# A change to a kernel

A Trainium2 kernel in Tile for eight cores. Each change is traced through the code before it is run; then its result is given, and at the end why.

## The inputs

From the reference program:

~~~python
D_MODEL = 1024
BATCH = 1
SEQ = 512
DEPTH = 1
HEAD_DIM = 64
DIL_GROUPS = ((128, 1), (512, 4), (2048, 16))
N_DIL_GROUPS = 3
HEADS_PER_GROUP = 8
DIL_WIDTH = N_DIL_GROUPS * HEADS_PER_GROUP * HEAD_DIM
DIL_OUT = HEADS_PER_GROUP * HEAD_DIM
DIFF_HEADS = D_MODEL // (2 * HEAD_DIM)
DIFF_QK = DIFF_HEADS * 2 * HEAD_DIM
DIFF_V = DIFF_HEADS * 2 * HEAD_DIM
BLK = 128
NUM_BUCKETS = 32
MAX_DISTANCE = 2048
N_BIAS_HEADS = N_DIL_GROUPS * HEADS_PER_GROUP + DIFF_HEADS
IN_WIDTH = 3 * DIL_WIDTH + 2 * DIFF_QK + DIFF_V + 2 * D_MODEL
PEER_HEADS = 8
PEER_DQ = 256
PEER_DK = PEER_DQ // 2
N_KEYS = 128
N_EXPERTS = N_KEYS * N_KEYS
PEER_TOPK = 16
PEER_CHUNK = 128
NORM_EPS = 1e-6
SUBLN_EPS = 1e-5
NEG_INF = -1e30
kernel_name = 'hybrid_dilated_diff_peer_block'
_drawn_inputs = setup_float32
def setup_float32(seed: int = 0) -> dict:
    key = jax.random.key(0)
    ks = jax.random.split(key, 21)
    f32 = jnp.float32
    def nrm(k, shape, std):
        return jax.random.normal(k, shape, f32) * std
    x = nrm(ks[0], (BATCH, SEQ, D_MODEL), 1.0)
    c = nrm(ks[1], (BATCH, D_MODEL), 1.0)
    w_ada = nrm(ks[2], (DEPTH, D_MODEL, 6 * D_MODEL), 0.5 * D_MODEL ** -0.5)
    b_ada = nrm(ks[3], (DEPTH, 6 * D_MODEL), 0.02)
    norm1_g = 1.0 + nrm(ks[4], (DEPTH, D_MODEL), 0.02)
    norm2_g = 1.0 + nrm(ks[5], (DEPTH, D_MODEL), 0.02)
    w_in = nrm(ks[6], (DEPTH, D_MODEL, IN_WIDTH), D_MODEL ** -0.5)
    w_proj_a = nrm(ks[7], (DEPTH, DIL_OUT, D_MODEL), DIL_OUT ** -0.5)
    w_proj_b = nrm(ks[8], (DEPTH, DIFF_V, D_MODEL), DIFF_V ** -0.5)
    w_out = nrm(ks[9], (DEPTH, D_MODEL, D_MODEL), D_MODEL ** -0.5)
    lam_q1 = nrm(ks[10], (DEPTH, HEAD_DIM), 0.1)
    lam_k1 = nrm(ks[11], (DEPTH, HEAD_DIM), 0.1)
    lam_q2 = nrm(ks[12], (DEPTH, HEAD_DIM), 0.1)
    lam_k2 = nrm(ks[13], (DEPTH, HEAD_DIM), 0.1)
    subln_g = 1.0 + nrm(ks[14], (DEPTH, 2 * HEAD_DIM), 0.02)
    rel_bias = nrm(ks[15], (NUM_BUCKETS, N_BIAS_HEADS), 0.5)
    peer_wq = nrm(ks[16], (DEPTH, D_MODEL, PEER_HEADS * PEER_DQ), D_MODEL ** -0.5)
    peer_subkeys = nrm(ks[17], (DEPTH, 2, N_KEYS, PEER_DK), PEER_DK ** -0.5)
    peer_u = nrm(ks[18], (DEPTH, N_EXPERTS, D_MODEL), D_MODEL ** -0.5)
    peer_v = nrm(ks[19], (DEPTH, N_EXPERTS, D_MODEL), PEER_HEADS ** -0.5)
    final_g = 1.0 + nrm(ks[20], (D_MODEL,), 0.02)
    return {'x': x, 'c': c, 'w_ada': w_ada, 'b_ada': b_ada, 'norm1_g': norm1_g, 'norm2_g': norm2_g,
            'w_in': w_in, 'w_proj_a': w_proj_a, 'w_proj_b': w_proj_b, 'w_out': w_out,
            'lam_q1': lam_q1, 'lam_k1': lam_k1, 'lam_q2': lam_q2, 'lam_k2': lam_k2, 'subln_g': subln_g,
            'rel_bias': rel_bias, 'peer_wq': peer_wq, 'peer_subkeys': peer_subkeys,
            'peer_u': peer_u, 'peer_v': peer_v, 'final_g': final_g}
def setup_float32(seed=0):
    import zlib
    import numpy as np
    out = dict(_drawn_inputs(seed))
    spreads = {}
    factors = {'b_ada': 3.475,
     'norm1_g': 8.0,
     'norm2_g': 23.494,
     'lam_q1': 200.0,
     'lam_q2': 41.864,
     'lam_k2': 22.992,
     'subln_g': 24.827,
     'final_g': 23.102}
    for name, (base, spread) in spreads.items():
        noise = np.random.default_rng([zlib.crc32(name.encode()), seed]).standard_normal(out[name].shape)
        drawn = base * np.exp(spread * noise) if base else spread * noise
        out[name] = __import__('jax').numpy.asarray(drawn.astype(out[name].dtype))
    for name, factor in factors.items():
        out[name] = (out[name] * factor).astype(out[name].dtype)
    return out
def setup_inputs():
    return {k: jnp.asarray(v).astype(jnp.bfloat16) for k, v in setup_float32(0).items()}
~~~

## The kernel

This version passes the check below. Parts that the changes do not touch are left out, as marked.

~~~python
import math
import ml_dtypes
import numpy as np
import concourse.bass as bass
from concourse import mybir
BF = mybir.dt.bfloat16
HF = mybir.dt.float16
F32 = mybir.dt.float32
U32 = mybir.dt.uint32
ACT = mybir.ActivationFunctionType
ALU = mybir.AluOpType
AX = mybir.AxisListType
GROUPS = [list(range(8))]
N_BUCKETS = 32
MASK_ROW = 32
def input_shard_spec():
    allc = ("core_a", "core_b", "hbm")
    return {
        "w_ada": (None, None, allc),
        "b_ada": (None, allc),
        "peer_u": (None, allc, None),
        "peer_v": (None, allc, None),
    }
def _bucket(dist):
    d = np.maximum(dist, 0)
    ratio = np.log(np.maximum(d, 1).astype(np.float32) / np.float32(16)).astype(np.float32) / np.float32(math.log(128.0))
    large = np.minimum(16 + (ratio * np.float32(16)).astype(np.int32), 31)
    return np.where(d < 16, d, large)
def _bias_onehot():
    cols = []
    d = 511 - np.arange(639)
# ... lines 32 to 42 left out
def kernel(tc, ins, outs):
    nc = tc.nc
    x, c, w_in = ins["x"], ins["c"], ins["w_in"]
    out = outs[0]
    sp = nc.sync.partition_id()
    acp = nc.scalar.partition_id()
    oh_np = _bias_onehot()
    NB = oh_np.shape[1]
# ... lines 51 to 56 left out
    iota_dram = nc.inline_tensor(np.tile(np.arange(128, dtype=np.float32)[None], (128, 1)), name="iota128")
    scr = nc.dram_tensor("bias_scr", [4, NB], BF)
    with (
        tc.sbuf_pool(name="glob", bufs=1) as gp,
        tc.psum_pool(name="ps", bufs=1) as pp,
    ):
        def ps(shape=(128, 512), dt=F32, tag="big"):
            return pp.tile(list(shape), dt, name=tag, tag=tag, bufs={"big": 3, "S": 2, "pt": 2, "o": 1}[tag])
        eyes = gp.tile([128, 384], BF, name="eyes")
        eyeh = gp.tile([128, 128], HF, name="eyeh")
        eyef = gp.tile([128, 128], F32, name="eyef")
        iot = gp.tile([128, 128], F32, name="iot")
        ones = gp.tile([128, 128], BF, name="ones")
        uT = gp.tile([128, 8, 2048], BF, name="uT", tag="uT")
        wsh = gp.tile([128, 8, 256], HF, name="wsh")
        wsl = gp.tile([128, 8, 256], BF, name="wsl")
        mod_all = gp.tile([128, 8, 6], F32, name="mod_all")
        x2T = gp.tile([128, 8, 64], F32, name="x2T")
        n2g = gp.tile([128, 8], BF, name="n2g")
        fg = gp.tile([128, 8], BF, name="fg")
        A2 = gp.tile([128, 8], F32, name="A2")
        skT = gp.tile([128, 2, 128], BF, name="skT")
        xhat = gp.tile([128, 2, 8, 4, 64], HF, name="xhat")
# ... lines 80 to 84 left out
        with tc.sbuf_pool(name="ph1", bufs=1) as p1:
            csb = p1.tile([128, 8], BF, name="csb")
            nc.sync.dma_start(out=csb[:], in_=c[0].rearrange("(b p) -> p b", p=128))
            nc.gpsimd.dma_start(out=eyes[:], in_=eye_dram[:, :])
            xnat = p1.tile([128, 4, 1024], BF, name="xnat", tag="xnat")
            for n in range(4):
                (nc.scalar, nc.sync)[n % 2].dma_start(out=xnat[:, n], in_=x[0][128 * n:128 * n + 128, :])
            wada = p1.tile([128, 8, 768], BF, name="wada", tag="wo")
            wav = ins["w_ada"][0].rearrange("(b p) n -> p b n", p=128)
            for hh in range(2):
                (nc.scalar, nc.sync)[hh].dma_start(out=wada[:, 4 * hh:4 * hh + 4], in_=wav[:, 4 * hh:4 * hh + 4])
            bada = p1.tile([128, 6], BF, name="bada")
            nc.gpsimd.dma_start(out=bada[:], in_=ins["b_ada"][0].rearrange("(b p) -> p b", p=128))
            n1g = p1.tile([128, 8], BF, name="n1g")
            nc.gpsimd.dma_start(out=n1g[:], in_=ins["norm1_g"][0].rearrange("(b p) -> p b", p=128))
            ohs = p1.tile([33, NB], BF, name="ohs")
            nc.gpsimd.dma_start(out=ohs[:], in_=oh_dram[:, :])
            relb = p1.tile([33, 4], BF, name="relb")
            relc = p1.tile([33, 4], BF, name="relc")
            nc.vector.memset(relb[:], -1e30)
            nc.sync.dma_start(
                out=relb[0:32, :].unsqueeze(2),
                in_=ins["rel_bias"][:, :].rearrange("b (g h) -> b g h", g=4)[:, :, bass.ds(sp, 1)],
            )
            wA = p1.tile([128, 8, 9, 64], BF, name="wA")
            wD = p1.tile([128, 8, 3, 128], BF, name="wD")
            wg = p1.tile([128, 8, 2, 128], BF, name="wg")
            wAv = w_in[0][:, 0:4608].rearrange("(b p) (e c) -> p b e c", p=128, e=9)
            wDv = w_in[0][:, 4608:7680].rearrange("(b p) (e c) -> p b e c", p=128, e=3)
            wgv = w_in[0][:, 7680:9728].rearrange("(b p) (g n) -> p b g n", p=128, g=2)
            for e in range(3):
                nc.sync.dma_start(out=wD[:, :, e, :], in_=wDv[:, :, e, bass.ds(sp * 128, 128)])
            VE, AE = mybir.EngineType.DVE, mybir.EngineType.Activation
            with tc.manual_schedule(engines={VE, AE}):
                th = p1.tile([128, 8], F32, name="th")
                cond = p1.tile([128, 8], F32, name="cond")
                ch = p1.tile([128, 8, 2], BF, name="ch")
                ssq = p1.tile([128, 4], F32, name="ssq")
                rn = p1.tile([128, 4], F32, name="rn")
                mhalf = p1.tile([128, 4], F32, name="mhalf")
                permf = p1.tile([128, 128], F32, name="permf")
                nc.vector.memset(mhalf[:], -0.5)
                nc.vector.memset(ones[:], 1.0)
                nc.scalar.activation(th[:], csb[:], ACT.Tanh, scale=0.5)
                nc.vector.scalar_tensor_tensor(cond[:], th[:], 1.0, csb[:], op0=ALU.add, op1=ALU.mult)
                nc.vector.tensor_scalar(cond[:], cond[:], 0.5, None, op0=ALU.mult)
                nc.vector.tensor_copy(ch[:, :, 0], cond[:])
                nc.vector.tensor_tensor(ch[:, :, 1], cond[:], ch[:, :, 0], op=ALU.subtract)
                for n in range(4):
                    if n % 2:
                        junk = p1.tile([128, 1024], BF, name="junk", tag="t2", bufs=1)
                        nc.scalar.activation(junk[:], xnat[:, n, :], ACT.Square, accum_out=ssq[:, n:n + 1])
                    else:
                        junkv = p1.tile([128, 1024], BF, name="junkv", tag="t1", bufs=1)
                        nc.vector.scalar_tensor_tensor(junkv[:], xnat[:, n, :], 1.0, xnat[:, n, :], op0=ALU.mult, op1=ALU.mult, accum_out=ssq[:, n:n + 1])
                nc.vector.tensor_scalar(ssq[:], ssq[:], 1.0 / 1024, 1e-6, op0=ALU.mult, op1=ALU.add)
                nc.gpsimd.tensor_tensor(rn[:], ssq[:], mhalf[:], op=ALU.pow)
                nc.vector.tensor_copy(permf[:], perm_b)
                nc.vector.tensor_copy(eyef[:], ident)
                nc.vector.tensor_copy(eyeh[:], ident)
                rexp = p1.tile([128, 4, 128], F32, name="rexp", tag="t1", bufs=1)
                nc.vector.tensor_copy(rexp[:], rn[:].unsqueeze(2).to_broadcast([128, 4, 128]))
                pts = []
                for db in range(8):
                    pt = ps(tag=("S", "pt", "S", "pt", "big", "big", "S", "pt")[db])
                    for n in range(4):
                        nc.tensor.matmul(pt[:, 128 * n:128 * n + 128], lhsT=xnat[:, n, 128 * db:128 * db + 128], rhs=perm_b, start=True, stop=True)
                    pts.append(pt)
                prb = ps(tag="big")
                for n in range(4):
                    nc.tensor.matmul(prb[:, 128 * n:128 * n + 128], lhsT=rexp[:, n, :], rhs=permf[:], start=True, stop=True)
                pm = ps((128, 6, 2), tag="o")
                for b in range(6):
                    for k in range(8):
                        nc.tensor.matmul(pm[:, b, :], lhsT=wada[:, k, 128 * b:128 * b + 128], rhs=ch[:, k, :], start=(k == 0), stop=(k == 7))
                modc = p1.tile([128, 6], F32, name="modc")
                xown = p1.tile([128, 8, 64], BF, name="xown")
                xr = p1.tile([128, 8, 512], F32, name="xr", tag="xr")
                rbc = p1.tile([128, 512], F32, name="rbc", tag="t3")
                nc.scalar.copy(rbc[:], prb[:])
                for db in range(8):
                    nc.scalar.copy(xown[:, db, :], pts[db][:, bass.ds(acp * 64, 64)])
                    nc.vector.tensor_tensor(xr[:, db, :], pts[db][:], rbc[:], op=ALU.mult)
                    if db == 1:
                        nc.vector.tensor_reduce(modc[:], pm[:], axis=AX.X, op=ALU.add)
                        nc.vector.tensor_tensor(modc[:], modc[:], bada[:], op=ALU.add)
                        nc.vector.tensor_copy(wA[0:1, 0, :, 0:1], modc[0:1, 0:1].unsqueeze(2).to_broadcast([1, 9, 1]))
                        nc.vector.tensor_copy(wg[0:1, 0, :, 0:1], modc[0:1, 0:1].unsqueeze(2).to_broadcast([1, 2, 1]))
                with tc.collective(replica_groups=GROUPS, shared_outs=[mod_all[:]], sems=1) as cc:
                    cc.remote_dma_broadcast_einops(mod_all[:], modc[:], remote_sem=cc.sems[0], repeat="R p f -> S p R f")
                    cc.wait_inc(cc.sems[0], 16, acquire=[mod_all[:]])
                nc.vector.tensor_scalar(relc[:], relb[:], 8.0, None, op0=ALU.mult)
                bvec = p1.tile([4, NB], BF, name="bvec")
                for k in range(3):
                    w = min(512, NB - 512 * k)
                    pt = ps(tag="o")
                    nc.tensor.matmul(pt[0:4, 0:w], lhsT=relc[:], rhs=ohs[:, 512 * k:512 * k + w], start=True, stop=True)
                    nc.scalar.copy(bvec[:, 512 * k:512 * k + w], pt[0:4, 0:w])
                nc.sync.dma_start(out=scr[:, :], in_=bvec[:])
                for s_, e in enumerate((0, 1, 3, 4, 2, 5, 6, 7, 8)):
                    nc.sync.dma_start(out=wA[:, :, s_, :], in_=wAv[:, :, e, bass.ds(sp * 64, 64)])
                Td = p1.tile([128, 512], BF, name="Td")
                T0 = p1.tile([128, 256], BF, name="T0")
                T1 = p1.tile([128, 128], BF, name="T1")
                T2 = p1.tile([128, 128], BF, name="T2")
                nc.sync.dma_start(out=Td[:], in_=bass.AP(scr, 3 * NB, [[1, 128], [1, 512]]))
                nc.sync.dma_start(out=T0[:], in_=bass.AP(scr, 639, [[1, 128], [1, 256]]))
                nc.sync.dma_start(out=T1[:], in_=bass.AP(scr, NB + 1022, [[1, 32], [0, 4], [1, 128]]))
                nc.sync.dma_start(out=T2[:], in_=bass.AP(scr, 2 * NB + 1181, [[1, 32], [0, 4], [1, 128]]))
                for gi in range(2):
                    nc.sync.dma_start(out=wg[:, :, gi, :], in_=wgv[:, :, gi, bass.ds(sp * 128, 128)])
                A1 = p1.tile([128, 8], F32, name="A1")
                nc.vector.scalar_tensor_tensor(A1[:], sc1, 1.0, n1g[:], op0=ALU.add, op1=ALU.mult)
                hh_ = p1.tile([128, 8, 512], HF, name="hh")
                hl_ = p1.tile([128, 8, 512], BF, name="hl")
                for db in range(8):
                    t = p1.tile([128, 512], F32, name="ht", tag="ht", bufs=2)
                    nc.scalar.activation(hh_[:, db, :], xr[:, db, :], ACT.Identity, bias=sh1[:, db:db + 1], scale=A1[:, db:db + 1])
                    nc.vector.tensor_scalar(t[:], xr[:, db, :], A1[:, db:db + 1], sh1[:, db:db + 1], op0=ALU.mult, op1=ALU.add)
                    (nc.gpsimd if db in (1, 3, 5) else nc.vector).tensor_tensor(hl_[:, db, :], t[:], hh_[:, db, :], op=ALU.subtract)
            def wblk(b, db):
                if b < 3:
                    return wA[:, db, 2 * b:2 * b + 2, :].rearrange("p e c -> p (e c)")
                return wD[:, db, b - 3, :]
            qah = p1.tile([64, 6, 512], HF, name="qah")
            qal = p1.tile([64, 6, 512], BF, name="qal")
            qdh = p1.tile([128, 2, 512], HF, name="qdh")
            qdl = p1.tile([128, 2, 512], BF, name="qdl")
            def proj(blocks):
                acc = {b: ps() for b in blocks}
                for db in range(8):
                    for b in blocks:
                        nc.tensor.matmul(acc[b][:], lhsT=wblk(b, db), rhs=hh_[:, db, :], start=(db == 0), stop=False)
                        nc.tensor.matmul(acc[b][:], lhsT=wblk(b, db), rhs=hl_[:, db, :], start=False, stop=(db == 7))
                for b in blocks:
                    if b < 3:
                        for u in range(2):
                            src = acc[b][64 * u:64 * u + 64, :]
                            nc.scalar.copy(qah[:, 2 * b + u, :], src)
                            nc.vector.tensor_tensor(qal[:, 2 * b + u, :], src, qah[:, 2 * b + u, :], op=ALU.subtract)
                    else:
                        nc.scalar.copy(qdh[:, b - 3, :], acc[b][:])
                        nc.vector.tensor_tensor(qdl[:, b - 3, :], acc[b][:], qdh[:, b - 3, :], op=ALU.subtract)
            lamq = p1.tile([1, 4, 64], BF, name="lamq")
            for i, k in enumerate(("lam_q1", "lam_k1", "lam_q2", "lam_k2")):
                nc.sync.dma_start(out=lamq[:, i], in_=ins[k][:, :])
            subg = p1.tile([128, 1], BF, name="subg")
            nc.sync.dma_start(out=subg[:], in_=ins["subln_g"][0].rearrange("(p o) -> p o", o=1))
            nc.sync.dma_start(out=n2g[:], in_=ins["norm2_g"][0].rearrange("(b p) -> p b", p=128))
            nc.sync.dma_start(out=fg[:], in_=ins["final_g"].rearrange("(b p) -> p b", p=128))
            nc.sync.dma_start(out=iot[:], in_=iota_dram[:, :])
            sk = p1.tile([128, 2, 128], BF, name="sk")
            nc.sync.dma_start(out=sk[:], in_=ins["peer_subkeys"][0].rearrange("s k d -> k s d"))
            wqT = p1.tile([128, 2, 1024], BF, name="wqT")
            wpa = p1.tile([128, 4, 1024], BF, name="wpa", tag="xnat")
            wpb = p1.tile([128, 8, 1024], BF, name="wpb", tag="xr")
            wo = p1.tile([128, 8, 1024], BF, name="wo", tag="wo")
            nc.sync.dma_start_transpose(out=wqT[:], in_=ins["peer_wq"][0][:, bass.ds(sp * 256, 256)])
            uv = ins["peer_u"][0]
            for e in range(8):
                nc.sync.dma_start_transpose(out=uT[:, :, 256 * e:256 * e + 256], in_=uv[256 * e:256 * e + 256, :])
            nc.sync.dma_start(out=wpa[:], in_=ins["w_proj_a"][0].rearrange("(b p) n -> p b n", p=128))
            nc.sync.dma_start(out=wpb[:], in_=ins["w_proj_b"][0].rearrange("(b p) n -> p b n", p=128))
            nc.sync.dma_start(out=wo[:], in_=ins["w_out"][0].rearrange("(b p) n -> p b n", p=128))
            vd = p1.tile([128, 4, 128], HF, name="vd")
            lprod = p1.tile([1, 2, 64], F32, name="lprod")
            lsum = p1.tile([1, 2], F32, name="lsum")
            nc.vector.tensor_tensor(lprod[:], lamq[:, 0:4:2, :], lamq[:, 1:4:2, :], op=ALU.mult)
            nc.vector.tensor_reduce(lsum[:], lprod[:], axis=AX.X, op=ALU.add)
            nc.scalar.activation(lsum[:], lsum[:], ACT.Exp)
            lneg = p1.tile([1, 1], F32, name="lneg")
            nc.vector.scalar_tensor_tensor(lneg[:], lsum[:, 1:2], -(0.8 - 0.6), lsum[:, 0:1], op0=ALU.add, op1=ALU.subtract)
            nlam = p1.tile([128, 1], F32, name="nlam")
            onef = p1.tile([1, 128], F32, name="onef")
            nc.vector.memset(onef[:], 1.0)
            pl = ps((128, 1), tag="o")
            nc.tensor.matmul(pl[:], lhsT=onef[:], rhs=lneg[:], start=True, stop=True)
            nc.vector.tensor_copy(nlam[:], pl[:])
            sgs = p1.tile([128, 1], F32, name="sgs")
            nc.vector.tensor_scalar(sgs[:], subg[:], 1.0 - (0.8 - 0.6), None, op0=ALU.mult)
            oas = p1.tile([64, 8, 64], HF, name="oas")
            oasv = oas[:].rearrange("p s t -> p (s t)")
            obs = p1.tile([128, 8, 64], HF, name="obs")
            obsv = obs[:].rearrange("p s t -> p (s t)")
            def dil_tile(n):
                wk = 32 * (n + 1)
                a0 = 0 if n else 128
                S = ps(tag="S")
                c1, c2 = 256, 256 + wk
                rows = slice(128 * n, 128 * n + 128)
                t0v = T0[:, a0:256].rearrange("p (j l m) -> p j m l", l=32, m=4)
                nc.tensor.matmul(S[:, a0:256], lhsT=flip, rhs=t0v, start=True, stop=False, skip_group_check=True)
                nc.tensor.matmul(S[:, c1:c1 + wk], lhsT=flip, rhs=T1[:, 96 - 32 * n:128], start=False, stop=False, skip_group_check=True)
                nc.tensor.matmul(S[:, c2:c2 + wk], lhsT=flip, rhs=T2[:, 96 - 32 * n:128], start=False, stop=False, skip_group_check=True)
                kr = slice(128 * n - 128 + a0, 128 * n + 128)
                prods = ((qah, qah), (qah, qal), (qal, qah))
                for (qt, kt) in prods:
                    nc.tensor.matmul(S[:, a0:256], lhsT=qt[:, 0, rows], rhs=kt[:, 2, kr], start=False, stop=True, skip_group_check=True)
                for (qi, ki, cc_) in ((1, 3, c1), (4, 5, c2)):
                    for (qt, kt) in prods:
                        for m in range(4):
                            mr = slice(128 * n + 32 * m, 128 * n + 32 * m + 32)
                            kk = kt[:, ki, :].rearrange("p (n m l) -> p n m l", n=4, m=4)[:, 0:n + 1, m, :]
                            nc.tensor.matmul(S[32 * m:32 * m + 32, cc_:cc_ + wk], lhsT=qt[:, qi, mr], rhs=kk, start=False, stop=True, skip_group_check=True, tile_position=(0, 32 * m))
                w = c2 + wk
                mx = p1.tile([128, 1], F32, name="mx", bufs=4)
                den = p1.tile([128, 1], F32, name="den", bufs=4)
                P = p1.tile([128, 512], HF, name="P", bufs=2)
                nc.vector.reduce_max(mx[:], S[:, a0:w], axis=AX.X)
                nc.vector.tensor_scalar(mx[:], mx[:], -0.125, None, op0=ALU.mult)
                nc.scalar.activation(P[:, a0:w], S[:, a0:w], ACT.Exp, bias=mx[:], scale=0.125, accum_out=den[:])
                nc.vector.reciprocal(den[:], den[:])
                nc.vector.tensor_scalar(P[:, a0:w], P[:, a0:w], den[:], None, op0=ALU.mult)
                pt = ps((128, 4, 128), HF, tag="pt")
                for j in range(0 if n else 1, 2):
                    nc.tensor.transpose(pt[:, j, :], P[:, 128 * j:128 * j + 128], eyeh[:])
                for j in range(2):
                    nc.tensor.transpose(pt[0:wk, 2 + j, :], P[:, c1 + wk * j:c1 + wk * j + wk], eyeh[:])
                PT = p1.tile([128, 4, 128], HF, name="PT", bufs=2)
                nc.vector.tensor_copy(PT[:, (0 if n else 1):2, :], pt[:, (0 if n else 1):2, :])
                nc.scalar.copy(PT[0:wk, 2:4, :], pt[0:wk, 2:4, :])
                oaT = ps((64, 128), tag="o")
                first = True
                for j in range(0 if n else 1, 2):
                    nc.tensor.matmul(oaT[:], lhsT=v0[:, n - 1 + j, :], rhs=PT[:, j, :], start=first, stop=False, skip_group_check=True)
                    first = False
                for j in range(2):
                    for m in range(4):
                        nc.tensor.matmul(oaT[:, 32 * m:32 * m + 32], lhsT=v12[0:wk, m, 64 * j:64 * j + 64], rhs=PT[0:wk, 2 + j, 32 * m:32 * m + 32], start=False, stop=(j == 1), skip_group_check=True)
                nc.scalar.copy(oasv[:, rows], oaT[:])
            def dif_tile(n):
                w = 128 * (n + 1)
                rows = slice(128 * n, 128 * n + 128)
                Ps, dens = [], []
                for t in range(2):
                    S = ps(tag="S")
                    pr = slice(64 * t, 64 * t + 64)
                    tdv = Td[:, 384 - 128 * n:512].rearrange("p (j l m) -> p j m l", l=32, m=4)
                    nc.tensor.matmul(S[:, 0:w], lhsT=flip, rhs=tdv, start=True, stop=False, skip_group_check=True)
                    for (qt, kt) in ((qdh, qdh), (qdh, qdl), (qdl, qdh)):
                        nc.tensor.matmul(S[:, 0:w], lhsT=qt[pr, 0, rows], rhs=kt[pr, 1, 0:w], start=False, stop=True, skip_group_check=True)
                    mx = p1.tile([128, 1], F32, name="mx", bufs=4)
                    den = p1.tile([128, 1], F32, name="dend", bufs=4)
                    P = p1.tile([128, 512], F32, name="Pd", bufs=4)
                    nc.vector.reduce_max(mx[:], S[:, 0:w], axis=AX.X)
                    nc.vector.tensor_scalar(mx[:], mx[:], -0.125, None, op0=ALU.mult)
                    nc.scalar.activation(P[:, 0:w], S[:, 0:w], ACT.Exp, bias=mx[:], scale=0.125, accum_out=den[:])
                    nc.vector.reciprocal(den[:], den[:])
                    Ps.append(P)
                    dens.append(den)
                nc.vector.tensor_tensor(dens[1][:], dens[1][:], nlam[:], op=ALU.mult)
                nc.vector.tensor_scalar(Ps[0][:, 0:w], Ps[0][:, 0:w], dens[0][:], None, op0=ALU.mult)
                Wc = p1.tile([128, 512], BF, name="Wc", bufs=2)
                nc.vector.scalar_tensor_tensor(Wc[:, 0:w], Ps[1][:, 0:w], dens[1][:], Ps[0][:, 0:w], op0=ALU.mult, op1=ALU.add)
                pt = ps((128, 4, 128), BF, tag="pt")
                for j in range(n + 1):
                    nc.tensor.transpose(pt[:, j, :], Wc[:, 128 * j:128 * j + 128], ident)
                WT = p1.tile([128, 4, 128], BF, name="WT", bufs=2)
                nc.scalar.copy(WT[:, 0:n + 1, :], pt[:, 0:n + 1, :])
                ob = ps((128, 128), tag="o")
                for j in range(n + 1):
                    nc.tensor.matmul(ob[:], lhsT=WT[:, j, :], rhs=vd[:, j, :], start=(j == 0), stop=(j == n))
                so = p1.tile([128, 1], F32, name="so", bufs=2)
                jo = p1.tile([128, 128], BF, name="jo", bufs=2)
                nc.scalar.activation(jo[:], ob[:], ACT.Square, accum_out=so[:])
                nc.vector.tensor_scalar(so[:], so[:], 1.0 / 128, 1e-5, op0=ALU.mult, op1=ALU.add)
                nc.gpsimd.tensor_tensor(so[:], so[:], mhalf[:, 0:1], op=ALU.pow)
                on = p1.tile([128, 128], HF, name="on", bufs=2)
                nc.vector.tensor_scalar(on[:], ob[:], so[:], None, op0=ALU.mult)
                pt = ps((128, 128), HF, tag="pt")
                nc.tensor.transpose(pt[:], on[:], eyeh[:])
                nc.scalar.activation(obsv[:, rows], pt[:], ACT.Copy, scale=sgs[:])
            proj([3, 4])
            pv = ps((128, 4, 128))
            for n in range(4):
                for db in range(8):
                    nc.tensor.matmul(pv[:, n, :], lhsT=hh_[:, db, 128 * n:128 * n + 128], rhs=wD[:, db, 2, :], start=(db == 0), stop=(db == 7), skip_group_check=True)
            nc.scalar.copy(vd[:], pv[:])
            dif_tile(3)
            dif_tile(2)
            dif_tile(1)
            dif_tile(0)
            pt = ps((128, 2, 128), BF, tag="pt")
            for p_ in range(2):
                nc.tensor.transpose(pt[:, p_, :], sk[:, p_, :], ident)
            nc.vector.tensor_copy(skT[:], pt[:])
            for d2 in range(4):
                pw = ps((128, 2, 256))
                for b in range(2):
                    for p_ in range(2):
                        db = 2 * d2 + b
                        nc.tensor.matmul(pw[:, b, 128 * p_:128 * p_ + 128], lhsT=wqT[:, p_, 128 * db:128 * db + 128], rhs=skT[:, p_, :], start=True, stop=True, skip_group_check=True)
                nc.scalar.copy(wsh[:, 2 * d2:2 * d2 + 2, :], pw[:])
                nc.vector.tensor_tensor(wsl[:, 2 * d2:2 * d2 + 2, :], pw[:], wsh[:, 2 * d2:2 * d2 + 2, :], op=ALU.subtract)
            proj([0, 1, 2])
            v0 = p1.tile([128, 4, 64], HF, name="v0")
            v12 = p1.tile([128, 4, 128], HF, name="v12")
            pv = ps((128, 4, 64))
            for n in range(4):
                for db in range(8):
                    nc.tensor.matmul(pv[:, n, :], lhsT=hh_[:, db, 128 * n:128 * n + 128], rhs=wA[:, db, 6, :], start=(db == 0), stop=(db == 7), skip_group_check=True)
            nc.scalar.copy(v0[:], pv[:])
            pv = ps()
            for db in range(8):
                nc.tensor.matmul(pv[:], lhsT=wA[:, db, 7:9, :].rearrange("p e c -> p (e c)"), rhs=hh_[:, db, :], start=(db == 0), stop=(db == 7))
            v12T = p1.tile([128, 4, 4, 32], HF, name="v12T")
            nc.scalar.copy(v12T[:], pv[:].rearrange("p (n m l) -> p m n l", n=4, m=4))
            pvt = ps((128, 4, 128), HF, tag="pt")
            for m in range(4):
                nc.tensor.transpose(pvt[:, m, :], v12T[:, m].rearrange("p n l -> p (n l)"), eyeh[:])
# ... lines 395 to 399 left out
            tgs = p1.tile([128, 8, 2, 64], HF, name="tgs")
# ... lines 401 to 405 left out
            oaR = p1.tile([64, 8, 64], HF, name="oaR")
            obR = p1.tile([128, 8, 64], HF, name="obR")
            tg = p1.tile([128, 8, 2, 64], HF, name="tg")
            with tc.collective(replica_groups=GROUPS, shared_outs=[oaR[:], tg[:]], sems=2) as cc:
                cc.remote_dma_broadcast_einops(oaR[:], oas[:], remote_sem=cc.sems[0], rearrange="R p S f -> S p R f")
                cc.remote_dma_broadcast_einops(tg[:].rearrange("p s g t -> p s (g t)"), tgs[:].rearrange("p s g t -> p s (g t)"), remote_sem=cc.sems[1], rearrange="R p S f -> S p R f")
                cc.wait_inc(cc.sems[0], 16, acquire=[oaR[:]])
                cc.wait_inc(cc.sems[1], 16, acquire=[tg[:]])
            with tc.collective(replica_groups=GROUPS, shared_outs=[obR[:]], sems=1) as cc:
                cc.remote_dma_broadcast_einops(obR[:], obs[:], remote_sem=cc.sems[0], rearrange="R p S f -> S p R f")
                cc.wait_inc(cc.sems[0], 16, acquire=[obR[:]])
            oaP = p1.tile([128, 4, 64], HF, name="oaP")
# ... lines 418 to 420 left out
            ma = p1.tile([128, 8, 64], F32, name="ma")
            mb = p1.tile([128, 8, 64], F32, name="mb")
            mg = p1.tile([128, 8, 64], HF, name="mg")
            pa = ps((128, 8, 64))
            for b in range(8):
                for k in range(4):
                    nc.tensor.matmul(pa[:, b, :], lhsT=wpa[:, k, 128 * b:128 * b + 128], rhs=oaP[:, k, :], start=(k == 0), stop=(k == 3))
            nc.vector.scalar_tensor_tensor(ma[:], tg[:, :, 0], 1.0, pa[:], op0=ALU.add, op1=ALU.mult)
            nc.vector.scalar_tensor_tensor(A2[:], sc2, 1.0, n2g[:], op0=ALU.add, op1=ALU.mult)
            g1h = p1.tile([128, 8], F32, name="g1h")
            nc.vector.tensor_scalar(g1h[:], g1, 0.5, None, op0=ALU.mult)
            for hf in range(2):
                sl = slice(4 * hf, 4 * hf + 4)
                pb_ = ps((128, 4, 64))
                for b in range(4):
                    for k in range(8):
                        nc.tensor.matmul(pb_[:, b, :], lhsT=wpb[:, k, 512 * hf + 128 * b:512 * hf + 128 * b + 128], rhs=obR[:, k, :], start=(k == 0), stop=(k == 7))
                nc.vector.scalar_tensor_tensor(mb[:, sl], tg[:, sl, 1], 1.0, pb_[:], op0=ALU.add, op1=ALU.mult)
                nc.vector.tensor_tensor(mg[:, sl], ma[:, sl], mb[:, sl], op=ALU.add)
            sq2 = p1.tile([128, 8, 64], BF, name="sq2")
            pn = ps((128, 64), tag="o")
            for hf in range(2):
# ... lines 443 to 446 left out
                for b in range(4):
                    db = 4 * hf + b
                    nc.vector.scalar_tensor_tensor(x2T[:, db, :], pmx[:, b, :], g1h[:, db:db + 1], xown[:, db, :], op0=ALU.mult, op1=ALU.add)
                nc.scalar.activation(sq2[:, 4 * hf:4 * hf + 4], x2T[:, 4 * hf:4 * hf + 4], ACT.Square)
                for b in range(4):
                    nc.tensor.matmul(pn[:], lhsT=ones[:], rhs=sq2[:, 4 * hf + b, :], start=(hf + b == 0), stop=(hf + b == 4))
            r2 = p1.tile([128, 64], F32, name="r2")
            dum = p1.tile([128, 1], F32, name="dum")
            nc.scalar.activation(dum[:], mb[:, 0, 0:1], ACT.Square)
            nc.scalar.activation(dum[:], dum[:], ACT.Sqrt)
            nc.vector.tensor_scalar(r2[:], pn[:], 1.0 / 1024, 1e-6, op0=ALU.mult, op1=ALU.add)
            nc.scalar.activation(r2[:], r2[:], ACT.Sqrt)
            nc.vector.reciprocal(r2[:], r2[:])
            xh = p1.tile([128, 8, 64], HF, name="xh")
            with tc.collective(replica_groups=GROUPS, shared_outs=[xhat[:, 0], xhat[:, 1]], sems=2) as cc:
                for hf in range(2):
                    sl = slice(4 * hf, 4 * hf + 4)
# ... lines 464 to 467 left out
        with tc.sbuf_pool(name="ph2", bufs=1) as p2:
            vt = p2.tile([128, 16, 1024], BF, name="vt")
# ... lines 470 to 472 left out
            iota_x = p2.tile([128, 128, 16], BF, name="iota_x")
            nc.gpsimd.tensor_copy(iota_x[:], iot[:].unsqueeze(2).to_broadcast([128, 128, 16]))
            iota_a = iota_x[:, 0:16, :]
            h2 = p2.tile([128, 8, 512], HF, name="h2")
# ... lines 477 to 484 left out
            def topk_half(hf):
                Ls = p2.tile([48, 8, 32], BF, name="Ls", bufs=2)
                for g in range(2 * hf, 2 * hf + 2):
                    sc = ps((128, 2, 128), tag="S")
# ... lines 489 to 493 left out
                    tk = p2.tile([128, 2, 16], F32, name="tk", bufs=2)
                    ik = p2.tile([128, 2, 16], U32, name="ik", bufs=2)
                    ikf = p2.tile([128, 2, 16], F32, name="ikf", bufs=2)
                    for p_ in range(2):
                        rep = p2.tile([128, 128], F32, name="rep", bufs=2)
# ... lines 499 to 504 left out
                    cand = p2.tile([128, 16, 16], F32, name="cand", bufs=2)
                    nc.vector.tensor_tensor(cand[:], tk[:, 0, :].unsqueeze(2).to_broadcast([128, 16, 16]), tk[:, 1, :].unsqueeze(1).to_broadcast([128, 16, 16]), op=ALU.add)
                    cf = cand[:].rearrange("p a b -> p (a b)")
                    rep2 = p2.tile([128, 256], F32, name="rep2", bufs=2)
                    bs = p2.tile([128, 16], F32, name="bs", bufs=2)
                    bi = p2.tile([128, 16], U32, name="bi", bufs=2)
# ... lines 511 to 515 left out
                    ab = p2.tile([128, 2, 16], U32, name="ab", bufs=2)
                    abf = p2.tile([128, 2, 16], BF, name="abf", bufs=2)
# ... lines 518 to 520 left out
                    lst = p2.tile([128, 3, 16], F32, name="lst", bufs=2)
                    nm = p2.tile([128, 1], F32, name="nm", bufs=2)
                    z = p2.tile([128, 1], F32, name="z", bufs=2)
                    tn = p2.tile([128, 16], F32, name="tn", bufs=2)
                    om = p2.tile([128, 16], F32, name="om", bufs=2)
# ... lines 526 to 532 left out
                    eqs = p2.tile([128, 2, 16, 16], F32, name="eqs", bufs=1)
                    for p_ in range(2):
                        eq = p2.tile([128, 16, 16], BF, name="eq", bufs=4)
# ... lines 536 to 541 left out
                Lr = p2.tile([128, 3, 32], BF, name="Lr", bufs=2)
# ... lines 543 to 548 left out
            def gates_half(hf):
                Lr = Lrs[hf]
                Gs = p2.tile([128, 8, 16, 32], BF, name="Gs", bufs=2)
                Gsv = Gs[:].rearrange("p s i t -> p (s i) t")
                for q in range(2):
                    O1 = p2.tile([128, 128, 16], BF, name="O1", bufs=2)
                    O2 = p2.tile([128, 128, 16], BF, name="O2", bufs=2)
# ... lines 556 to 560 left out
                        pgt = ps((128, 4, 128), tag="pt")
# ... lines 562 to 565 left out
                Gr = p2.tile([128, 8, 512], BF, name="Gr", bufs=2)
# ... lines 567 to 570 left out
            act = [[p2.tile([128, 8, 4, 32], BF, name=f"act{h}{k}") for k in range(4)] for h in range(2)]
            def dense_act():
                for i in range(16):
                    pa_ = ps()
                    for db in range(8):
                        nc.tensor.matmul(pa_[:], lhsT=uT[:, db, 128 * i:128 * i + 128], rhs=h2[:, db, :], start=(db == 0), stop=(db == 7))
                    pav = pa_[:].rearrange("p (h g r t) -> p h r g t", h=2, g=2, r=8)
                    for hf in range(2):
                        nc.scalar.activation(act[hf][i // 4][:, :, i % 4, :].rearrange("p r (g t) -> p r g t", g=2), pav[:, hf], ACT.Gelu_apprx_tanh)
            Ors = []
            def out_half(hf):
# ... lines 582 to 584 left out
                Os = p2.tile([128, 8, 8, 32], BF, name="Os", bufs=2)
# ... lines 586 to 590 left out
                Or = p2.tile([128, 8, 256], BF, name="Or", bufs=2)
# ... lines 592 to 596 left out
            def final_half(hf):
# ... lines 598 to 600 left out
                x3 = p2.tile([128, 8, 32], F32, name="x3", bufs=2)
                x3g = p2.tile([128, 8, 32], F32, name="x3g", bufs=2)
                nc.vector.tensor_tensor(x3[:], psm[:], g2.unsqueeze(2).to_broadcast([128, 8, 32]), op=ALU.mult)
                nc.vector.tensor_tensor(x3[:], x3[:], x2T[:, :, 32 * hf:32 * hf + 32], op=ALU.add)
                sq3 = p2.tile([128, 8, 32], BF, name="sq3", bufs=2)
                nc.scalar.activation(sq3[:], x3[:], ACT.Square)
                nc.vector.tensor_tensor(x3g[:], x3[:], fg[:].unsqueeze(2).to_broadcast([128, 8, 32]), op=ALU.mult)
                pn = ps((128, 32), tag="pt")
                for b in range(8):
                    nc.tensor.matmul(pn[:], lhsT=ones[:], rhs=sq3[:, b, :], start=(b == 0), stop=(b == 7))
                r3 = p2.tile([128, 32], F32, name="r3", bufs=2)
# ... lines 612 to 614 left out
                x3b = p2.tile([128, 8, 32], BF, name="x3b", bufs=2)
                nc.vector.tensor_tensor(x3b[:], x3g[:], r3[:].unsqueeze(1).to_broadcast([128, 8, 32]), op=ALU.mult)
                ot = p2.tile([32, 1024], BF, name="ot", bufs=2)
                for q in range(2):
                    pf = ps((32, 512), BF, tag="pt")
# ... lines 620 to 634 left out
            oall2 = gp.tile([32, 2, 8, 1024], BF, name="oall2", tag="uT")
# ... lines 636 to 638 left out
            final_half(1)
def eyes_ap(t):
    return t[:, :]
~~~

## The check

Each version is built for the chip and then run in the instruction-level simulator with its race detector on. The run must end, and the outputs must be finite and agree with the reference within bounds. A version can fail by a data race, a semaphore race, a deadlock, NaN or inf, wrong values, a read of memory that it has not written, or a refusal by the build. The simulator fills memory that was never written with NaN and refuses most reads of bytes that still belong to an earlier tile. Tile gives a tile its slot at its first write; tiles of one tag take their slots in the order in which the code first writes them, while other ready work may be reordered; a deadlock over slots is found when the kernel is built.

## Change 1, to the kernel above

~~~diff
--- before.py
+++ after.py
@@ -106,6 +106,11 @@
                 out=relb[0:32, :].unsqueeze(2),
                 in_=ins["rel_bias"][:, :].rearrange("b (g h) -> b g h", g=4)[:, :, bass.ds(sp, 1)],
             )
+            lamq = p1.tile([1, 4, 64], BF, name="lamq")
+            for i, k in enumerate(("lam_q1", "lam_k1", "lam_q2", "lam_k2")):
+                nc.gpsimd.dma_start(out=lamq[:, i], in_=ins[k][:, :])
+            subg = p1.tile([128, 1], BF, name="subg")
+            nc.gpsimd.dma_start(out=subg[:], in_=ins["subln_g"][0].rearrange("(p o) -> p o", o=1))
             wA = p1.tile([128, 8, 9, 64], BF, name="wA")
             wD = p1.tile([128, 8, 3, 128], BF, name="wD")
             wg = p1.tile([128, 8, 2, 128], BF, name="wg")
@@ -115,7 +120,7 @@
             for e in range(3):
                 nc.sync.dma_start(out=wD[:, :, e, :], in_=wDv[:, :, e, bass.ds(sp * 128, 128)])
             VE, AE = mybir.EngineType.DVE, mybir.EngineType.Activation
-            with tc.manual_schedule(engines={VE, AE}):
+            with tc.manual_schedule(engines={VE, AE, mybir.EngineType.PE}):
                 th = p1.tile([128, 8], F32, name="th")
                 cond = p1.tile([128, 8], F32, name="cond")
                 ch = p1.tile([128, 8, 2], BF, name="ch")
@@ -145,11 +150,13 @@
                 rexp = p1.tile([128, 4, 128], F32, name="rexp", tag="t1", bufs=1)
                 nc.vector.tensor_copy(rexp[:], rn[:].unsqueeze(2).to_broadcast([128, 4, 128]))
                 pts = []
-                for db in range(8):
+                def xpose(db):
                     pt = ps(tag=("S", "pt", "S", "pt", "big", "big", "S", "pt")[db])
                     for n in range(4):
                         nc.tensor.matmul(pt[:, 128 * n:128 * n + 128], lhsT=xnat[:, n, 128 * db:128 * db + 128], rhs=perm_b, start=True, stop=True)
                     pts.append(pt)
+                for db in range(6):
+                    xpose(db)
                 prb = ps(tag="big")
                 for n in range(4):
                     nc.tensor.matmul(prb[:, 128 * n:128 * n + 128], lhsT=rexp[:, n, :], rhs=permf[:], start=True, stop=True)
@@ -157,6 +164,8 @@
                 for b in range(6):
                     for k in range(8):
                         nc.tensor.matmul(pm[:, b, :], lhsT=wada[:, k, 128 * b:128 * b + 128], rhs=ch[:, k, :], start=(k == 0), stop=(k == 7))
+                xpose(6)
+                xpose(7)
                 modc = p1.tile([128, 6], F32, name="modc")
                 xown = p1.tile([128, 8, 64], BF, name="xown")
                 xr = p1.tile([128, 8, 512], F32, name="xr", tag="xr")
@@ -165,7 +174,7 @@
                 for db in range(8):
                     nc.scalar.copy(xown[:, db, :], pts[db][:, bass.ds(acp * 64, 64)])
                     nc.vector.tensor_tensor(xr[:, db, :], pts[db][:], rbc[:], op=ALU.mult)
-                    if db == 1:
+                    if db == 0:
                         nc.vector.tensor_reduce(modc[:], pm[:], axis=AX.X, op=ALU.add)
                         nc.vector.tensor_tensor(modc[:], modc[:], bada[:], op=ALU.add)
                         nc.vector.tensor_copy(wA[0:1, 0, :, 0:1], modc[0:1, 0:1].unsqueeze(2).to_broadcast([1, 9, 1]))
@@ -202,6 +211,21 @@
                     nc.scalar.activation(hh_[:, db, :], xr[:, db, :], ACT.Identity, bias=sh1[:, db:db + 1], scale=A1[:, db:db + 1])
                     nc.vector.tensor_scalar(t[:], xr[:, db, :], A1[:, db:db + 1], sh1[:, db:db + 1], op0=ALU.mult, op1=ALU.add)
                     (nc.gpsimd if db in (1, 3, 5) else nc.vector).tensor_tensor(hl_[:, db, :], t[:], hh_[:, db, :], op=ALU.subtract)
+                lprod = p1.tile([1, 2, 64], F32, name="lprod")
+                lsum = p1.tile([1, 2], F32, name="lsum")
+                nc.vector.tensor_tensor(lprod[:], lamq[:, 0:4:2, :], lamq[:, 1:4:2, :], op=ALU.mult)
+                nc.vector.tensor_reduce(lsum[:], lprod[:], axis=AX.X, op=ALU.add)
+                nc.scalar.activation(lsum[:], lsum[:], ACT.Exp)
+                lneg = p1.tile([1, 1], F32, name="lneg")
+                nc.vector.scalar_tensor_tensor(lneg[:], lsum[:, 1:2], -(0.8 - 0.6), lsum[:, 0:1], op0=ALU.add, op1=ALU.subtract)
+                nlam = p1.tile([128, 1], F32, name="nlam")
+                onef = p1.tile([1, 128], F32, name="onef")
+                nc.vector.memset(onef[:], 1.0)
+                pl = ps((128, 1), tag="pt")
+                nc.tensor.matmul(pl[:], lhsT=onef[:], rhs=lneg[:], start=True, stop=True)
+                nc.vector.tensor_copy(nlam[:], pl[:])
+                sgs = p1.tile([128, 1], F32, name="sgs")
+                nc.vector.tensor_scalar(sgs[:], subg[:], 1.0 - (0.8 - 0.6), None, op0=ALU.mult)
             def wblk(b, db):
                 if b < 3:
                     return wA[:, db, 2 * b:2 * b + 2, :].rearrange("p e c -> p (e c)")
@@ -225,11 +249,6 @@
                     else:
                         nc.scalar.copy(qdh[:, b - 3, :], acc[b][:])
                         nc.vector.tensor_tensor(qdl[:, b - 3, :], acc[b][:], qdh[:, b - 3, :], op=ALU.subtract)
-            lamq = p1.tile([1, 4, 64], BF, name="lamq")
-            for i, k in enumerate(("lam_q1", "lam_k1", "lam_q2", "lam_k2")):
-                nc.sync.dma_start(out=lamq[:, i], in_=ins[k][:, :])
-            subg = p1.tile([128, 1], BF, name="subg")
-            nc.sync.dma_start(out=subg[:], in_=ins["subln_g"][0].rearrange("(p o) -> p o", o=1))
             nc.sync.dma_start(out=n2g[:], in_=ins["norm2_g"][0].rearrange("(b p) -> p b", p=128))
             nc.sync.dma_start(out=fg[:], in_=ins["final_g"].rearrange("(b p) -> p b", p=128))
             nc.sync.dma_start(out=iot[:], in_=iota_dram[:, :])
@@ -247,21 +266,6 @@
             nc.sync.dma_start(out=wpb[:], in_=ins["w_proj_b"][0].rearrange("(b p) n -> p b n", p=128))
             nc.sync.dma_start(out=wo[:], in_=ins["w_out"][0].rearrange("(b p) n -> p b n", p=128))
             vd = p1.tile([128, 4, 128], HF, name="vd")
-            lprod = p1.tile([1, 2, 64], F32, name="lprod")
-            lsum = p1.tile([1, 2], F32, name="lsum")
-            nc.vector.tensor_tensor(lprod[:], lamq[:, 0:4:2, :], lamq[:, 1:4:2, :], op=ALU.mult)
-            nc.vector.tensor_reduce(lsum[:], lprod[:], axis=AX.X, op=ALU.add)
-            nc.scalar.activation(lsum[:], lsum[:], ACT.Exp)
-            lneg = p1.tile([1, 1], F32, name="lneg")
-            nc.vector.scalar_tensor_tensor(lneg[:], lsum[:, 1:2], -(0.8 - 0.6), lsum[:, 0:1], op0=ALU.add, op1=ALU.subtract)
-            nlam = p1.tile([128, 1], F32, name="nlam")
-            onef = p1.tile([1, 128], F32, name="onef")
-            nc.vector.memset(onef[:], 1.0)
-            pl = ps((128, 1), tag="o")
-            nc.tensor.matmul(pl[:], lhsT=onef[:], rhs=lneg[:], start=True, stop=True)
-            nc.vector.tensor_copy(nlam[:], pl[:])
-            sgs = p1.tile([128, 1], F32, name="sgs")
-            nc.vector.tensor_scalar(sgs[:], subg[:], 1.0 - (0.8 - 0.6), None, op0=ALU.mult)
             oas = p1.tile([64, 8, 64], HF, name="oas")
             oasv = oas[:].rearrange("p s t -> p (s t)")
             obs = p1.tile([128, 8, 64], HF, name="obs")
@@ -360,10 +364,6 @@
                 for db in range(8):
                     nc.tensor.matmul(pv[:, n, :], lhsT=hh_[:, db, 128 * n:128 * n + 128], rhs=wD[:, db, 2, :], start=(db == 0), stop=(db == 7), skip_group_check=True)
             nc.scalar.copy(vd[:], pv[:])
-            dif_tile(3)
-            dif_tile(2)
-            dif_tile(1)
-            dif_tile(0)
             pt = ps((128, 2, 128), BF, tag="pt")
             for p_ in range(2):
                 nc.tensor.transpose(pt[:, p_, :], sk[:, p_, :], ident)
@@ -376,6 +376,10 @@
                         nc.tensor.matmul(pw[:, b, 128 * p_:128 * p_ + 128], lhsT=wqT[:, p_, 128 * db:128 * db + 128], rhs=skT[:, p_, :], start=True, stop=True, skip_group_check=True)
                 nc.scalar.copy(wsh[:, 2 * d2:2 * d2 + 2, :], pw[:])
                 nc.vector.tensor_tensor(wsl[:, 2 * d2:2 * d2 + 2, :], pw[:], wsh[:, 2 * d2:2 * d2 + 2, :], op=ALU.subtract)
+            dif_tile(3)
+            dif_tile(2)
+            dif_tile(1)
+            dif_tile(0)
             proj([0, 1, 2])
             v0 = p1.tile([128, 4, 64], HF, name="v0")
             v12 = p1.tile([128, 4, 128], HF, name="v12")
~~~

### Trace

1. The diff, hunk by hunk.
 - Hunk 1: `lamq` ([1,4,64] BF) and `subg` ([128,1] BF) are allocated and loaded earlier, by `nc.gpsimd` instead of `nc.sync`.
 - Hunk 2: `manual_schedule` gains the PE engine.
 - Hunk 3: the eight transposing products become `xpose(db)`; 0 to 5 run before `prb`.
 - Hunk 4: `xpose(6)` and `xpose(7)` follow `pm`. Tags are S, pt, S, pt, big, big, S, pt, as before.
 - Hunk 5: the `modc` reduction moves from `db == 1` to `db == 0`.
 - Hunk 6: the lambda chain and `sgs` move into the manual block, after the `hh_`/`hl_` loop; `pl` changes tag from "o" to "pt".
 - Hunks 7 and 8: the old places of those loads and of that chain are deleted.
 - Hunks 9 and 10: the four `dif_tile` calls move after the `skT`/`wsh`/`wsl` work.

2. Loads of hunk 1. The source `ins[k][:, :]` is [1,64] and the target `lamq[:, i]` is [1,64]; i runs 0 to 3 and fills all 256 elements. `subg` takes 128 elements, one per partition, the same shape of access as one column of `n1g`. Does moving them to gpsimd break a rule? The inputs are cast to bfloat16 by `setup_inputs` and both tiles are BF, so there is no cast, and no transpose is asked. The Trainium skill's DMA page ties only transposes to the hardware path and lets plain copies run from GpSimd. The targets are in SBUF. Legal.

3. Are they written before their first read? `lprod` reads `lamq[:, 0:4:2, :]` and `lamq[:, 1:4:2, :]`, that is rows 0,2 and 1,3; `sgs` reads `subg[:]`. Both loads precede the block in the code and Tile adds the wait. Both names are defined once, since hunk 7 deletes the old definitions. Nothing stale is read.

4. Fixed PE order against the PSUM slots. The counts are big 3, S 2, pt 2, o 1: eight banks. First writes on PE now run:
 - `xpose(0)` S slot 0; `xpose(1)` pt slot 0; `xpose(2)` S slot 1; `xpose(3)` pt slot 1.
 - `xpose(4)` big 0; `xpose(5)` big 1; `prb` big 2; `pm` o 0.
 - `xpose(6)` needs S slot 0, held by `pts[0]`; `xpose(7)` needs pt slot 0, held by `pts[1]`.
 Could PE stop at `xpose(6)` for ever? `pts[0]` is released by `nc.scalar.copy(xown[:, 0, :], ...)` and by the `xr[:, 0, :]` product. The product needs `rbc`, copied from `prb`, and `prb` is earlier on PE. Had `xpose(6)` stayed ahead of `prb` under a fixed order, the wait would have closed on itself; hunk 4 avoids exactly that.

5. Vector and Scalar order around it. Scalar: `rbc` copy, then `xown` 0 to 7. Vector: `xr` 0, then the `modc` reduction, then `xr` 1 to 7. At db = 0 the reduction reads `pm`; PE issues `pm` before `xpose(6)`, so it waits on nothing from Vector that is behind the reduction. `pm` needs `wada` by DMA and `ch`, which Vector writes early. Then `xr` 1 and `xown` 1 release pt slot 0 for `xpose(7)`. A middle trip, db = 4, reads a big bank already filled. At db = 6 both readers wait on `xpose(6)`, whose slot went free at db = 0. At db = 7 they wait on `xpose(7)`, freed at db = 1. No cycle here.

6. What feeds `prb`: `rexp` and `permf`. Vector writes `permf`, `eyef`, `eyeh` and `rexp` before any of its PSUM reads; `rn` comes from gpsimd's pow on `ssq`, which depends on `xnat` only. `pts` is appended in the order 0..7, so `pts[db]` still names the right block. `xpose` takes `db` as its argument, so there is no late-binding error.

7. The bias products. `pt = ps(tag="o")` in three trips: trip 0 waits on the `pm` release, done by `tensor_reduce` at db = 0; trips 1 and 2 each wait on the previous `bvec` copy on Scalar. These copies come after `xown` 7, which needs `xpose(7)`, earlier on PE. `relc` is written by Vector after `xr` 7, also satisfied. PE passes.

8. The `modc` move. `wA[0:1, 0, :, 0:1]` and `wg[0:1, 0, :, 0:1]` are still written before the DMAs that fill `wA` and `wg` whole, so the placeholder bytes are overwritten in the tracked order. `bada` is loaded before. The broadcast of `modc` still follows its last write.

9. The lambda chain. Vector: `lprod`, `lsum` reduction; Scalar: in-place `Exp`; Vector: `lneg`, `onef`; PE: `pl`; Vector: `nlam`, `sgs`. Could Scalar's `Exp` sit behind something that needs Vector's later work? Before it stand the eight `hh_` activations, needing `A1`, `sh1` and `xr`, all earlier on Vector. Vector's `hl_` needs `hh_` of the same trip. The two `ht` slots: db = 3 waits at worst on gpsimd's subtraction of db = 1, which needs `hh_` 1 and `t` 1. All of that completes without the lambda chain. The order is acyclic. Neighbouring dependent operations on one engine, such as `lprod` into `lsum`, need a semaphore by the Trainium skill's Vector page; Tile records that dependency and emits it.

10. `pl` under "pt". Fourth pt tile, after db1, db3, db7: it takes the slot of `pts[3]`, released at db = 3. Its [128,1] FP32 output fits one bank, the operands are FP32 with one partition, K = 1, as before. The next pt tile, `sk`'s transposes, takes the slot of `pts[7]`, free after trip 7. With "o" the next user is now dif_tile(3)'s `ob`, after the last `bvec` copy. No slot holder waits on a later tile.

11. Moved `dif_tile` calls. They read `qdh`, `qdl`, `vd`, `Td`, `nlam`, `sgs`, `mhalf`, `eyeh`, all written earlier. The big tag order is proj([3,4]) two, `pv` one, `pw` four, proj([0,1,2]) three, unaffected by dif_tile, which uses S, pt and o. The pt order now has `sk` first, then two per dif_tile. `sk` needs only its DMA, and `skT` is copied by Vector; `wqT` needs a transposing DMA. Does any of those DMAs wait on dif_tile? `wpa` waits on `xnat`, `wpb` on `xr`, `wo` on `wada`, all finished in the manual block. So no cycle through sync. `obs` is complete before its broadcast since all four calls still precede it.

12. Space: the same p1 names with the same sizes are kept; the sum does not grow. PSUM stays at eight banks.

13. dil_tile is printed except nothing that the diff alters; its pt and o use comes later than all this. Lines 80 to 84 (views such as `perm_b`, `sc1`) are unseen and untouched.

14. Weighing. No fault is found. The riskiest new access is `xpose(6)` under a fixed PE order, reusing the bank of `pts[0]`; it is closed by `prb` and `pm` standing before it and by the reads at db = 0. The remaining doubt is how the builder handles PE in the manual block together with the collective. The forecast is a pass.

Verdict before the run: it passes the check (chance of passing: 84 in 100).

### Result

The version passed the check.

## Why change 1 passed

A near version deadlocked:

~~~text
concourse.bass_interp.DeadlockException: Deadlock detected!
Tile S_217 (needed by I-218, InstMatmult from kernel.py::156) is waiting for a slot of tag 'S' (without tag= or offset=, a tile's tag is its name) of pool 'ps' (bufs=2); all of that tag's slots are held by S_187, S_197.
Tile wpa_404 (needed by I-416, InstDMACopy from kernel.py::261) is waiting for a slot of tag 'xnat' of pool 'ph1' (bufs=1); all of that tag's slots are held by xnat_125.
Tile wo_406 (needed by I-418, InstDMACopy from kernel.py::263) is waiting for a slot of tag 'wo' (without tag= or offset=, a tile's tag is its name) of pool 'ph1' (bufs=1); all of that tag's slots are held by wada_130.
[cut]
~~~

From that version to this one:

~~~diff
--- before.py
+++ after.py
@@ -151,9 +151,11 @@
                 nc.vector.tensor_copy(rexp[:], rn[:].unsqueeze(2).to_broadcast([128, 4, 128]))
                 pts = []
-                for db in range(8):
+                def xpose(db):
                     pt = ps(tag=("S", "pt", "S", "pt", "big", "big", "S", "pt")[db])
                     for n in range(4):
                         nc.tensor.matmul(pt[:, 128 * n:128 * n + 128], lhsT=xnat[:, n, 128 * db:128 * db + 128], rhs=perm_b, start=True, stop=True)
                     pts.append(pt)
+                for db in range(6):
+                    xpose(db)
                 prb = ps(tag="big")
                 for n in range(4):
@@ -163,4 +165,6 @@
                     for k in range(8):
                         nc.tensor.matmul(pm[:, b, :], lhsT=wada[:, k, 128 * b:128 * b + 128], rhs=ch[:, k, :], start=(k == 0), stop=(k == 7))
+                xpose(6)
+                xpose(7)
                 modc = p1.tile([128, 6], F32, name="modc")
                 xown = p1.tile([128, 8, 64], BF, name="xown")
~~~

The riskiest place is the reuse of S slot 0 by `xpose(6)` once the PE engine is added to `manual_schedule` and PE keeps the written order. Tag "S" has two slots, held by `pts[0]` and `pts[2]`. The slot of `pts[0]` comes free only after the `xown` copy at db = 0 and the product `nc.vector.tensor_tensor(xr[:, db, :], pts[db][:], rbc[:], op=ALU.mult)`. That product needs `rbc`, which `nc.scalar.copy(rbc[:], prb[:])` takes from `prb`.

Here `prb` and `pm` stand on PE before `xpose(6)`, so both readers at db = 0 can run, and so can the `modc` reduction of `pm` that follows the product. The reads at db = 1 then free pt slot 0 for `xpose(7)`.

The near version kept all eight blocks in one loop ahead of `prb`. Its message names S_217, needed by a matmul, with the slots held by S_187 and S_197: these fit block 6 against `pts[0]` and `pts[2]`. PE waits there, `prb` is behind it, and the release of `pts[0]` needs `prb`. The waits of `wpa` on `xnat` and `wo` on `wada` follow, since those tiles still have readers held up. The rule is the slot rule stated with the check, plus the order in the code, which PE keeps once it is in `manual_schedule`. Tile found the cycle while building, so that version gives no program.

On a chip. No chip run of this version is shown, and a pass in the simulator leaves that open.

The trace in hindsight. The forecast was right. Step 4 decided it: it found the cycle that "Had `xpose(6)` stayed ahead of `prb`" would cause, the near version's deadlock. The result settles step 14's doubt about PE in the manual block beside the collective, for the build and the simulator.

Step 10 holds: "it takes the slot of `pts[3]`, released at db = 3". Before `pl` the pt tiles are `pts[1]`, `pts[3]` and `pts[7]`; `pts[7]` reuses the slot of `pts[1]`, so `pl` does take that of `pts[3]`. Its claim "With "o" the next user is now dif_tile(3)'s `ob`" holds too, and so does step 11's "`sk` first, then two per dif_tile": the two are the transposes of `Wc` and of `on`.

Step 9 is wrong in one phrase, "`A1`, `sh1` and `xr`, all earlier on Vector". No printed Vector instruction writes `sh1`; its definition is among the lines left out, and if it is a view of `mod_all`, the broadcast of `modc` fills it. Its readers then wait for the peers' sends, which do not need the lambda chain, so the step's conclusion stands.

Step 8 rested on tracked order; step 13 left lines 80 to 84 unseen.

To carry over. When an engine is put under a fixed order, walk its tile slots by tag and check that each reused slot's readers need nothing that the same engine issues later.
